# A change to a kernel

A Trainium2 kernel in raw Bass. Each change is traced through the code before it is run; then its result is given, and at the end why.

## The inputs

From the reference program:

~~~python
D_MODEL = 1024
BATCH = 1
SEQ = 256
DEPTH = 1
CHUNK = 64
EPS = 1e-6
LRU_WIDTH = D_MODEL
LRU_HEADS = 8
LRU_HEAD_DIM = LRU_WIDTH // LRU_HEADS
LRU_CONV = 4
LRU_C = 8.0
CONV_WIDTH = D_MODEL
CONV_GROUPS = 8
CONV_K = 3
N_BRANCHES = 2
IN_COLS = 2 * LRU_WIDTH + 3 * CONV_WIDTH + N_BRANCHES * D_MODEL
PEER_HEADS = 8
PEER_NKEYS = 128
PEER_N = PEER_NKEYS * PEER_NKEYS
PEER_DKEY = 256
PEER_HALF = PEER_DKEY // 2
PEER_TOPK = 16
PEER_BLOCK = 128
DEPTH_2 = 2
N_MIXERS = 4
ROPE_THETA = 500000.0
Q_BLOCK = 128
LN_EPS = 1e-5
RMS_EPS = 1e-6
MAX_POS_OFFSET = 4096
DIFF_HEADS = 8
DIFF_HEAD_DIM = 64
FOX_HEADS = 16
FOX_HEAD_DIM = 64
MLA_HEADS = 16
MLA_NOPE = 64
MLA_ROPE = 32
MLA_V = 64
MLA_Q_RANK = 384
MLA_KV_RANK = 256
MOBA_HEADS = 16
MOBA_HEAD_DIM = 64
MOBA_BLOCK = 256
MOBA_TOPK = 3
MOBA_Q_CHUNK = 32
PARTIAL_ROT = 64 // 4
D_FF = 2816
CONV_WIDTH_2 = 3
DEEPNORM_ALPHA = (2 * DEPTH_2) ** 0.25
DEEPNORM_BETA = (8 * DEPTH_2) ** -0.25
_drawn_inputs = setup_inputs
def setup_inputs(seed=0):
    out = dict(first_inputs(seed))
    for name, value in second_inputs(seed + 1).items():
        if name != "x":
            out[name + "_2"] = value
    return out
def setup_inputs(seed=0):
    import zlib
    import numpy as np
    out = dict(_drawn_inputs(seed))
    spreads = {}
    factors = {'b_a': 37.703,
     'b_x': 25.341,
     'diff_lambda_q2_2': 8.0,
     'diff_lambda_k2_2': 8.0,
     'diff_subln_g_2': 86.277,
     'ffn_conv_b_2': 8.0,
     'diff_lambda_q1_2': 64.0,
     'diff_lambda_k1_2': 8.0}
    for name, (base, spread) in spreads.items():
        noise = np.random.default_rng([zlib.crc32(name.encode()), seed]).standard_normal(out[name].shape)
        drawn = base * np.exp(spread * noise) if base else spread * noise
        out[name] = __import__('jax').numpy.asarray(drawn.astype(out[name].dtype))
    for name, factor in factors.items():
        out[name] = (out[name] * factor).astype(out[name].dtype)
    return out
~~~

## The kernel

This version passes the check below. Parts that the changes do not touch are left out, as marked.

~~~python
import math
from contextlib import ExitStack
import numpy as np
import concourse.bass as bass
from concourse import mybir
F32 = mybir.dt.float32
F32R = mybir.dt.float32r
I32 = mybir.dt.int32
U32 = mybir.dt.uint32
ALU = mybir.AluOpType
ACT = mybir.ActivationFunctionType
AX = mybir.AxisListType
SEQ, D = 256, 1024
PARTS = 128
TB = SEQ // PARTS
KC = D // PARTS
HALF = 512
EPS_RMS, EPS_LN = 1e-6, 1e-5
MIX_GROUPS = 7
HEADS, NKEYS = 8, 128
# ... lines 21 to 24 left out
SCALE = 64 ** -0.5
# ... lines 26 to 30 left out
NP = 17
IDENT, PERM, IOTA, FREQ, HSEL = 0, 128, 256, 384, 385
NCONST = 401
ROUNDS, OF_ROUND = 4, 16
EARLY = ROUNDS * OF_ROUND
PAIRS, LEAD = (NKEYS - EARLY) // 2, 3
EXTRA = 16
# ... lines 38 to 48 left out
        self.eng, self.sem, self.base, self.n = eng, sem, 0, 0
# ... lines 50 to 83 left out
class Piece:
# ... lines 85 to 91 left out
    def slot(self):
# ... lines 93 to 104 left out
        return sum(1 for n in HELD if n < self.n and n % RING == self.slot)
# ... lines 106 to 109 left out
    def done(self):
# ... lines 111 to 120 left out
def piece_u(k):
    return Piece(f"early{k // OF_ROUND}", k % OF_ROUND) if k < EARLY else Piece("inner", k - EARLY)
# ... lines 123 to 138 left out
def build(nc, x, w_mix, w_gate, w_out, w_query, keys, u_tab, v_tab, diff_qk, diff_v, diff_out,
# ... lines 140 to 142 left out
    with ctx:
        def sb(name, shape, dt=F32):
            return ctx.enter_context(nc.sbuf_tensor(name, shape, dt))
        def sem(name):
            return ctx.enter_context(nc.semaphore(name))
        routed = nc.dram_tensor("routed", (NKEYS, PARTS, ROUTED), F32, kind="Internal").ap()
        repacked = nc.dram_tensor("repacked", (PARTS, 2 * EXTRA), F32, kind="Internal").ap()
# ... lines 150 to 158 left out
        params = sb("params", [PARTS, KC * NP])
# ... lines 160 to 163 left out
        with ExitStack() as over_arena:
            def over(name, n, dt=F32R):
                return over_arena.enter_context(nc.sbuf_tensor(name, [PARTS, n], dt))
# ... lines 167 to 173 left out
        with ExitStack() as over_arena:
            def over(name, n, dt=F32R):
                return over_arena.enter_context(nc.sbuf_tensor(name, [PARTS, n], dt))
# ... lines 177 to 182 left out
        with ExitStack() as over_arena:
            def over(name, n, dt=F32R):
                return over_arena.enter_context(nc.sbuf_tensor(name, [PARTS, n], dt))
# ... lines 186 to 188 left out
        ps = ctx.enter_context(nc.psum_tensor("ps", [PARTS, 8 * HALF], F32))
        def bank(b, lo=0, n=HALF):
            return ps[:, b * HALF + lo:b * HALF + lo + n]
# ... lines 192 to 201 left out
        def cols(t, p, lo=0, n=D):
            return t[:, p.slot * D + lo:p.slot * D + lo + n]
# ... lines 204 to 224 left out
        def activations_of(j, it=0):
            return at(arena, it * (4 * SEQ) + j * SEQ, SEQ)
        def groups_until(p):
            return min(GROUPS, max(0, (p - LEAD + 1) * GROUPS // (PAIRS - LEAD - 1)))
# ... lines 229 to 240 stand in the diff
            return t[:, :].rearrange("p (c t) -> p c t", c=KC)[:, 4 * (n % 2):4 * (n % 2) + 4, n // 2 * PARTS:(n // 2 + 1) * PARTS]
        ident = consts[:, IDENT:IDENT + PARTS]
        perm = consts[:, PERM:PERM + PARTS]
        iota = consts[:, IOTA:IOTA + PARTS]
        freq = consts[:, FREQ:FREQ + 1]
        head_sel = consts[:, HSEL:HSEL + 16]
        slot_index = subln[:, :].bitcast(U32)
        slot_weight, slot_i, slot_j = (h_tok[:, SEQ * n:SEQ * (n + 1)].rearrange("p (b n) -> p b n", b=TB) for n in range(3))
        one_hot = [h_tok[:, 512 * n:512 * n + 512] for n in (1, 2)]
        one_hot_w = [[h_tok[:, (12 + u) * PARTS:(13 + u) * PARTS] for u in range(4)],
# ... lines 251 to 262 stand in the diff
        rows = part(20992, 2 * D)
        mask = part(23040, 512)
        ones256 = part(23552, SEQ)
        ones = part(23552, PARTS)
        rope = part(23808, 2 * SEQ)
# ... lines 268 to 289 left out
        idxu = part(tk + 7424, 128).bitcast(U32)
        posu = part(tk + 7552, 64).bitcast(U32)
        digit = part(tk + 7616, 64).bitcast(U32)
# ... lines 293 to 335 left out
        slot_loaded, slot_high, slot_low, slot_done = (
            [sem(f"slot_{what}{s}") for s in range(RING)] for what in ("loaded", "high", "low", "done"))
        x_loaded = [sem(f"x_loaded{b}") for b in range(TB)]
        ffn_params_loaded = sem("ffn_params_loaded")
        consts_loaded, small_loaded, params_loaded = sem("consts_loaded"), sem("small_loaded"), sem("params_loaded")
        keys_loaded, rows_loaded, pos_loaded = sem("keys_loaded"), sem("rows_loaded"), sem("pos_loaded")
        zeros_ready, zeroed = sem("zeros_ready"), sem("zeroed")
# ... lines 343 to 350 stand in the diff
        turned_high, xc_high, merged_high, coef_high = (
            sem(n) for n in ("turned_high", "xc_high", "merged_high", "coef_high"))
        xc_low, merged_low, coef_low = (sem(n) for n in ("xc_low", "merged_low", "coef_low"))
        dve_steps, act_steps = sem("dve_steps"), sem("act_steps")
        pool_ready, filler_ready = sem("pool_ready"), sem("filler_ready")
# ... lines 356 to 367 left out
        gelu_ready, coef_ready = sem("gelu_ready"), sem("coef_ready")
# ... lines 369 to 437 left out
        def _(sp):
            def load(p, src, n=D):
                if not (isinstance(p.before, int) and p.before == 0):
                    sp.wait_ge(slot_low[p.slot], p.before)
                sp.dma_start(cols(raw, p, 0, n), src).then_inc(slot_loaded[p.slot], 16)
            def pick(t, i):
                return t[i] if isinstance(i, int) else t[bass.ds(i, 1)].rearrange("o p n -> (o p) n")
            def mix_round(c):
                for g in range(MIX_GROUPS):
                    if opening(c) and g == 2:
                        sp.dma_start(lambdas, lambdas_in.partition_broadcast(PARTS)).then_inc(small_loaded, 16)
                        sp.dma_start(subln[:, :], subln_in.partition_broadcast(PARTS)).then_inc(small_loaded, 16)
                    load(Piece("mix", g, c, 8), pick(w_mix[g], c))
                load(Piece("mix", 7, c, 8), pick(w_gate, c), 2 * PARTS)
            for b in range(TB):
                sp.dma_start(h_tok[:, b * D:b * D + HALF], x[:, b, 0:HALF]).then_inc(x_loaded[b], 16)
            sp.dma_start(params[:, :], params_in).then_inc(params_loaded, 16)
            rounds(sp, KC, mix_round)
            sp.dma_start(keysT, keys).then_inc(keys_loaded, 16)
            for k in range(KC):
                load(Piece("mix_out", k), w_out[k])
            for it in range(ROUNDS):
                for q in range(4 * it, 4 * it + 4):
                    load(piece_query(q), w_query[q])
                if it == 0:
                    sp.wait_ge(h_ready, TB)
                    sp.dma_start(h_saved, h_tok[:, :]).then_inc(h_kept, 16)
                for k in range(it * OF_ROUND, (it + 1) * OF_ROUND):
                    load(piece_u(k), u_tab[k])
            by_place = repacked.rearrange("(q t) (a n) -> a t q n", t=EXTRA, a=2)
            for k in range(EARLY, NKEYS):
                if k == EARLY + 10:
                    sp.wait_ge(chosen_ready, ROUNDS)
                    for a in range(2):
# ... lines 472 to 478 stand in the diff
                    sp.dma_start(ffn_params, ffn_params_in).then_inc(ffn_params_loaded, 16)
                if j == NKEYS - 9:
                    sp.wait_ge(coef_low, NKEYS - 24)
                    sp.wait_ge(h_kept, 16)
                    sp.dma_start(h_back, h_saved).then_inc(h_back_loaded, 16)
                if j == NKEYS - 7:
                    sp.dma_start(rope[:, 0:SEQ].bitcast(I32), positions_in.partition_broadcast(PARTS)).then_inc(pos_loaded, 16)
                if j == NKEYS - 6:
                    sp.dma_start(mask, mask_in).then_inc(mask_loaded, 16)
                if j >= NKEYS - 2:
                    n = j - (NKEYS - 2)
                    sp.dma_start(fbias[:, 16 * n:16 * n + 16], forget_bias_in.rearrange("h o -> o h").partition_broadcast(PARTS)
                                 ).then_inc(bias_loaded, 16)
                load(piece_v(j, it), pick(v_tab, it * 4 + j))
                if j == 0:
                    sp.wait_ge(sel_turned, 1)
                    sp.wait_ge(group_done, GROUPS)
                    sp.wait_ge(scattered, 16 * SLOTS)
                    sp.wait_ge(scattered_extra, 16 * EXTRA)
                if j >= 4:
                    sp.wait_ge(coef_ready, it * 4 + (j - 3))
                sp.dma_start(routed_part[j % 4], pick(routed, it * 4 + j)).then_inc(routed_loaded[j % 4], 16)
            outer_steps(sp, outer_step)
            def attention_weights(kind, v_src, qk_src, out_src):
                if kind == "fox":
# ... lines 504 to 506 left out
                    sp.wait_ge(slot_low[p.slot], p.before)
                    sp.dma_start(by_head[:, :, 0:16], from_head[:, :, 0:16]).then_inc(forget_loaded, 16)
                    sp.dma_start(by_head[:, :, 16:], from_head[:, :, 0:PARTS - 16]).then_inc(slot_loaded[p.slot], 16)
# ... lines 510 to 516 left out
                def partners(n):
                    s = att_sems[0]
                    sp.wait_ge(s["qk_ready"], n + 1)
                    if n >= 1:
                        sp.wait_ge(s["rope_done"], n)
                    for lo in (0, 64):
                        for to, back in ((0, 8), (8, 0)):
                            sp.dma_start(rot[lo + to:lo + to + 8, :], qk[n % 2][lo + back:lo + back + 8, :]).then_inc(s["partners_loaded"], 16)
# ... lines 525 to 534 left out
            def ffn_weights(l):
# ... lines 536 to 542 left out
                ffn_steps(sp, step)
# ... lines 544 to 547 left out
            for n in range(2 * TB):
                sp.wait_ge(normed, 6 * 2 * TB + n + 1)
                sp.dma_start(out[:, n // 2, n % 2 * HALF:(n % 2 + 1) * HALF], h_tok[:, n * HALF:(n + 1) * HALF]).then_inc(stored, 16)
            sp.wait_ge(stored, 16 * 2 * TB)
        @block.gpsimd
        def _(pool):
# ... lines 554 to 563 left out
            second = Piece("mix", 1)
            pool.wait_ge(slot_low[0], 1)
            pool.wait_ge(slot_high[second.slot], 1)
            pool.tensor_tensor(cols(low, second), cols(raw, second), cols(high, second).bitcast(F32), ALU.subtract).then_inc(slot_low[second.slot], 1)
# ... lines 568 to 585 left out
            def scatter_extra(h):
                if h >= 1:
                    pool.wait_ge(scattered_extra, 16 * OF_HEAD * h)
                for n in range(OF_HEAD * h, OF_HEAD * (h + 1)):
                    pool.indirect_dma_start(entries, bass.IndirectOffsetOnAxis(ap=packed_index[:, n:n + 1], axis=0),
                                            packed_weight[:, n:n + 1], None, compute_op=ALU.add).then_inc(scattered_extra, 16)
            for h in range(HEADS):
# ... lines 593 to 597 left out
                if h == 5:
                    pool.wait_ge(packed_in, 16)
# ... lines 600 to 614 left out
        def _(a):
            chain = Chain(a, act_steps)
            for b in range(TB):
                a.dma_start(h_tok[:, b * D + HALF:(b + 1) * D], x[:, b, HALF:D]).then_inc(x_loaded[b], 16)
# ... lines 619 to 623 left out
            def sum_squares(k, b, centred):
# ... lines 625 to 628 left out
                bias = negmean[:, b:b + 1] if centred else 0.0
                squares_of_h = tmp if k < 2 else part(0, TB * D)
                a.activation(squares_of_h[:, b * D:(b + 1) * D], h_tok[:, b * D:(b + 1) * D], ACT.Square,
                             bias=bias, accum_out=sumsq[:, b:b + 1]).then_inc(sumsq_ready, 1)
# ... lines 633 to 639 left out
            def take_high(p, n=D):
                a.wait_ge(slot_loaded[p.slot], p.loads)
                if isinstance(p.before, int) and p.n == start_of("fox_f"):
                    a.wait_ge(forget_loaded, 16)
                if p.held is None and not (isinstance(p.before, int) and p.before == 0):
                    a.wait_ge(slot_done[p.slot], p.free)
                a.activation(w_high(p, 0, n), cols(raw, p, 0, n), ACT.Copy).then_inc(slot_high[p.slot], 1)
            def ahead(p, n=D):
                if p.n + RING < TOTAL:
                    take_high(p.later(RING), n)
            def evacuate_turned(k, quarters, gain=None):
                for n in quarters:
# ... lines 652 to 654 left out
                    else:
                        for i in range(4):
                            c = 4 * (n % 2) + i
                            ins = a.activation(turned_part(xh, n)[:, i], bank(4 + n, i * PARTS, PARTS), ACT.Copy,
                                               scale=params[:, c * NP + gain:c * NP + gain + 1])
# ... lines 660 to 666 left out
            for n in range(4):
# ... lines 668 to 670 left out
                for c in (2 * n, 2 * n + 1):
                    ins = a.activation(chunk_of(xh, c), bank(4 + n, c % 2 * SEQ, SEQ), ACT.Copy, scale=params[:, c * NP + G1:c * NP + G1 + 1])
# ... lines 673 to 676 left out
            a.activation(part(mx + 4200, KC), part(mx + 4200, KC), ACT.Exp, scale=-1.0).then_inc(lam_exp, 1)
            def take_root(n):
                a.wait_ge(m_ready, n)
                a.activation(root, msq, ACT.Sqrt, scale=0.25).then_inc(root_ready, 1)
            def merged_high_part(c):
                a.wait_ge(merged_ready, c + 1)
                a.activation(at(merged_h, c * SEQ, SEQ), at(arena, M_OUT + c * SEQ, SEQ), ACT.Copy).then_inc(merged_high, 1)
            def mix_round(c, last=False):
# ... lines 685 to 691 left out
                a.activation(vb_sb, bank(1, 0, SEQ), ACT.Copy).then_inc(vb_ready, 1)
                a.wait_ge(xc_ready, c + 1)
                if later:
                    a.wait_ge(slot_done[3], piece[7].later(-8).count)
                a.activation(chunk_of(yh, 0), xc, ACT.Copy).then_inc(xc_high, 1)
# ... lines 697 to 703 left out
                a.activation(tg, inner, ACT.Tanh, scale=GELU_C).then_inc(tg_ready, 1)
# ... lines 705 to 707 left out
                a.activation(tm, bank(4), ACT.Tanh, scale=0.5).then_inc(tm_ready, 1)
# ... lines 709 to 712 left out
                a.activation(tr, bank(5, 0, SEQ), ACT.Tanh, scale=0.5, bias=pst[:, HBA:HBA + 1])
                a.activation(ti, bank(5, SEQ, SEQ), ACT.Tanh, scale=0.5, bias=pst[:, HBX:HBX + 1]).then_inc(ri_ready, 1)
                a.wait_ge(ri_ready, c + 1)
                a.activation(tt, tr, ACT.Tanh, scale=pst[:, SP4:SP4 + 1], bias=pst[:, SP4:SP4 + 1]).then_inc(tt_ready, 1)
                a.activation(decay, tr, ACT.Exp, scale=pst[:, NSP4:NSP4 + 1],
                             bias=pst[:, NSP4:NSP4 + 1]).then_inc(decay_ready, 1)
# ... lines 719 to 731 left out
            def gelu_early(k):
                p = piece_u(k)
                a.wait_ge(slot_done[p.slot], p.done)
                a.activation(activations_of(k), bank(4 + k % 4, 0, SEQ), ACT.Gelu_apprx_tanh).then_inc(gelu_ready, 1)
            for it in range(ROUNDS):
                for q in range(4):
                    p = piece_query(4 * it + q)
                    a.wait_ge(slot_done[p.slot], p.done)
                    if it >= 1:
                        a.wait_ge(score_done, it)
                    if it >= 1 or q >= 2:
                        a.activation(qs[:, q * SEQ:(q + 1) * SEQ], bank(4 + q, 0, SEQ), ACT.Copy).then_inc(q_ready, 1)
                    ahead(p)
                for k in range(it * OF_ROUND, (it + 1) * OF_ROUND):
                    ahead(piece_u(k))
                    gelu_early(k)
                    if k % OF_ROUND == 0:
# ... lines 749 to 751 left out
                        for b in range(TB):
                            ins = a.activation(sc[it % 2][:, b * HALF:(b + 1) * HALF], bank(2 * (it % 2) + b), ACT.Copy)
# ... lines 754 to 758 left out
            def coef_high_part(j, it=0):
                a.wait_ge(coef_ready, it * 4 + (j + 1))
                if 2 <= j < NKEYS - HOLD:
                    p = piece_v(j - 2, it)
# ... lines 763 to 775 stand in the diff
                ahead(first)
                if p == PAIRS - 1:
# ... lines 778 to 794 stand in the diff
                    distance(1)
                    act_hot(0)
                    act_hot(1)
                for g in range(groups_until(p), groups_until(p + 1)):
                    a.wait_ge(group_done, g + 1)
                    if g + 2 < GROUPS:
                        distance(g + 2)
                    j = EARLY + 2 * (p + 1)
                    a.activation(group_of(g, j, NKEYS), scattered_group(g)[:, j:], ACT.Copy).then_inc(group_copied, 1)
# ... lines 804 to 814 left out
            def turned_group_high(k, g):
                a.wait_ge(turned, 4 * k + g + 1)
                a.activation(xh[:, g * HALF:(g + 1) * HALF], bank(GROUP_BANKS[g]), ACT.Copy, scale=subln_column).then_inc(turned_high, 1)
            def attention(kind, s, k_turn):
                if kind == "diff":
# ... lines 820 to 824 left out
                    a.activation(mask_r, mask, ACT.Copy)
                    a.activation(ident_r, ident, ACT.Copy).then_inc(mask_high, 1)
                if kind == "fox":
# ... lines 828 to 830 left out
                    a.activation(gate_e, gate_e, ACT.Exp, scale=-1.0).then_inc(fexp_ready, 1)
                    a.activation(ones_r, ones[0:32, :], ACT.Copy).then_inc(ones_high, 1)
                for k in range(2 if kind == "diff" else 1, KC):
                    ahead(Piece(f"{kind}_v", k))
                    if kind == "fox" and k == 3:
                        a.wait_ge(c16_ready, 1)
                        a.activation(c_rounded, c16, ACT.Copy).then_inc(c_high, 1)
                for b in range(4):
                    ins = a.activation(v_tok[:, b * HALF:(b + 1) * HALF], bank(b), ACT.Copy)
                ins.then_inc(s["v_ready"], 1)
                if kind == "diff":
                    a.wait_ge(rope_ready, 1)
                    a.activation(rot, rope, ACT.Copy, scale=0.0)
                def qk_out(it, e):
                    k_piece = Piece(f"{kind}_qk", 2 * e + 1, it, 4)
                    a.wait_ge(slot_done[k_piece.slot], k_piece.done)
                    if not opening(it):
                        a.wait_ge(s["rope_done" if kind == "diff" else "scores_done"], it * 2 + (e - 1))
                    a.activation(qk[e], bank(qk_bank(kind, it, e)), ACT.Copy).then_inc(s["qk_ready"], 1)
                def exponentials(it, e):
                    a.wait_ge(s["max_ready"], it * 2 + (e + 1))
                    for m in range(4):
                        n = keys_of(m % 2)
                        src = bank(2 * e + m // 2, m % 2 * SEQ, n) if kind == "diff" else sm[:, m * SEQ:m * SEQ + n]
                        ins = a.activation(pr[:, m * SEQ:m * SEQ + n], src, ACT.Exp,
                                           scale=SCALE, bias=nb4[:, m:m + 1], accum_out=l4[:, m:m + 1])
# ... lines 857 to 862 left out
                def result_before(it, e):
                    a.wait_ge(s["orstd_ready"], it * 2 + e)
                    for t in range(TB):
                        ins = a.activation(at(o_tok, it * 256 + (t * D + e * 128 - 128), PARTS), bank(7, t * PARTS, PARTS), ACT.Copy,
                                           scale=orstd[:, t:t + 1])
                    ins.then_inc(s["o_ready"], 1)
                def turned_probs(it, e):
                    a.wait_ge(s["turned"], it * 2 + (e + 1))
                    if kind == "diff":
                        ins = a.activation(pT[:, 0:384], bank(6, 0, 384), ACT.Copy)
                    else:
                        for m in range(2):
                            ins = a.activation(pT[:, m * 384:m * 384 + 384], bank(5 + m, 0, 384), ACT.Copy)
# ... lines 876 to 905 left out
                def pair_of_fox(it, e, last=False):
# ... lines 907 to 918 left out
                    a.activation(chunk_of(oh, n1 - 1), bank(7, 0, SEQ), ACT.Copy).then_inc(s["o_high"], 1)
# ... lines 920 to 939 left out
            def ffn(l):
                s = ffn_sems[l]
                def hidden(n, it=0, first=False):
                    e = n % 2
                    a.wait_ge(slot_done[piece_gate(l, n, it).slot], piece_gate(l, n, it).done)
                    a.activation(tiles_of(gate_sum[e]), half_of(4 + 2 * e, 1, n, it), ACT.Copy).then_inc(s["gate_half"], 1)
# ... lines 946 to 948 left out
                    a.wait_ge(slot_done[piece_up(l, n, it).slot], piece_up(l, n, it).done)
                    a.activation(tiles_of(up_sum[e]), half_of(5 + 2 * e, 1, n, it), ACT.Copy).then_inc(s["up_half"], 1)
                    ahead(piece_up(l, n, it))
                    a.wait_ge(s["hid_ready"], it * 4 + (n + 1))
                    if not first and n < FF_CHUNKS - HOLD:
                        p = piece_out(l, n - 2, it)
                        a.wait_ge(slot_done[p.slot], p.done)
                    a.activation(y_parts(n, FF_CHUNKS)[0], hid[n % 2], ACT.Copy).then_inc(s["hid_high"], 1)
# ... lines 957 to 975 left out
        def _(pe):
# ... lines 977 to 990 left out
            def project_in(p, dst, opens=False):
                pe.wait_ge(slot_low[p.slot], p.count)
                for k in range(KC):
                    if opens and k % 2 == 0:
                        pe.wait_ge(xT_ready, k // 2 + 1)
                    ins = products(dst, (cols(high, p, k * PARTS, PARTS), cols(low, p, k * PARTS, PARTS)),
                                   (chunk_of(xh, k), chunk_of(xl, k)), k == 0, k == KC - 1)
                ins.then_inc(slot_done[p.slot], 1)
            both = x_parts[:, :].rearrange("p (h k t) -> p h k t", h=2, k=KC)
            def project_in_halves(p, b):
                pe.wait_ge(slot_low[p.slot], p.count)
                for k in range(KC):
                    pe.matmul(bank(b).rearrange("p (h t) -> p h t", h=2), cols(high, p, k * PARTS, PARTS), both[:, :, k, :],
                              start=(k == 0), stop=False)
                    ins = pe.matmul(bank(b, 0, SEQ), cols(low, p, k * PARTS, PARTS), chunk_of(xh, k), start=False, stop=(k == KC - 1))
                ins.then_inc(slot_done[p.slot], 1)
            def project_in_tile(p, b, t, k_turn):
                pe.wait_ge(slot_low[p.slot], p.count)
# ... lines 1009 to 1015 left out
                if t == TB - 1:
                    ins.then_inc(slot_done[p.slot], 1)
            def project_tile(p, t, src_high, src_low, k, first, last, stop=False):
                pe.wait_ge(slot_low[p.slot], p.count)
# ... lines 1020 to 1027 left out
                for half in range(2):
                    pe.matmul(bank(2 * t + half), src_low[:, xs], w_high(p, half * HALF, HALF), start=first, stop=False)
                for half in range(2):
                    pe.matmul(bank(2 * t + half), src_high[:, xs], w_low(p, half * HALF, HALF), start=False, stop=False)
                for half in range(2):
                    ins = pe.matmul(bank(2 * t + half), src_high[:, xs], w_high(p, half * HALF, HALF), start=False, stop=stop)
                return ins
            def project_out(p, src_high, src_low, k, first, stop=False):
                for t in range(TB):
                    ins = project_tile(p, t, src_high, src_low, k, first, False, stop)
                ins.then_inc(slot_done[p.slot], 1)
            pe.wait_ge(filler_ready, 1)
            for n in range(FILLERS):
                pe.matmul(bank(n % 4, 0, HALF if n < 3 else PARTS), filler[:, 0:PARTS], filler[:, 0:HALF if n < 3 else PARTS], start=True, stop=True)
# ... lines 1042 to 1050 left out
            def mix_round(c):
# ... lines 1052 to 1055 left out
                for g, (dst, free) in enumerate(dsts):
                    if later and free is not None:
                        pe.wait_ge(free, c)
                    project_in(Piece("mix", g, c, 8), dst, opens=(opening(c) and g == 0))
                gate = Piece("mix", 7, c, 8)
                pe.wait_ge(xc_low, c + 1)
                pe.wait_ge(slot_low[gate.slot], gate.count)
# ... lines 1063 to 1067 left out
                ins.then_inc(slot_done[gate.slot], 1)
# ... lines 1069 to 1092 left out
            for it in range(ROUNDS):
                for q in range(0 if it else 2, 4):
                    if it >= 1:
                        pe.wait_ge(gelu_ready, it * OF_ROUND - 3 + q)
                    project_in(piece_query(4 * it + q), bank(4 + q, 0, SEQ))
                for k in range(it * OF_ROUND, (it + 1) * OF_ROUND):
                    if k % OF_ROUND < 4:
                        query_copied(it, k % OF_ROUND)
                    else:
                        pe.wait_ge(gelu_ready, k - 3)
                    project_in(piece_u(k), bank(4 + k % 4, 0, SEQ))
# ... lines 1104 to 1112 left out
                        ins.then_inc(score_done, 1)
            for p in range(PAIRS):
                if p == LEAD - 1:
                    pe.wait_ge(sc_ready, ROUNDS - 1)
                    pe.wait_ge(chosen_ready, ROUNDS)
# ... lines 1118 to 1138 stand in the diff
                pe.wait_ge(coef_low, it * 4 + (j + 1))
                if j < NKEYS - HOLD:
# ... lines 1141 to 1146 stand in the diff
                    turn(h_tok, 2, (0, 1))
                project_tile(piece_v(j), 1, *y_parts(j, NKEYS), 0, first=False, last=(j == NKEYS - 1))
            def values_of_diff():
                p = [Piece("diff_v", k) for k in range(KC)]
                pe.wait_ge(xT_ready, 4 * 2 + 1)
# ... lines 1152 to 1157 left out
                for k in range(4):
                    project_tile(p[k], 1, xh, xl, k, k == 0, False).then_inc(slot_done[p[k].slot], 1)
# ... lines 1160 to 1162 left out
            def forget_high(t):
                p = Piece("fox_f", 0)
                pe.wait_ge(slot_high[p.slot], p.count)
# ... lines 1166 to 1169 left out
            def forget_low():
                p = Piece("fox_f", 0)
                pe.wait_ge(slot_low[p.slot], p.count)
                for k in range(KC):
                    ins = pe.matmul(bank(5, 0, SEQ)[0:32, :], w_low(p, k * PARTS, 32), chunk_of(xh, k), start=False, stop=(k == KC - 1))
                ins.then_inc(slot_done[p.slot], 1)
            def values_of_fox():
# ... lines 1177 to 1188 left out
                for k in range(3):
# ... lines 1190 to 1193 left out
                    project_tile(p[k], 1, xh, xl, k, k == 0, False).then_inc(slot_done[p[k].slot], 1)
# ... lines 1195 to 1206 left out
            def attention(kind, s, k_turn):
# ... lines 1208 to 1211 left out
                def project(it, e, n):
                    project_in(Piece(f"{kind}_qk", 2 * e + n, it, 4), bank(qk_bank(kind, it, e), n * SEQ, SEQ))
# ... lines 1214 to 1251 left out
                def output(k, t):
# ... lines 1253 to 1262 left out
                    if t == 1 and p.held is None:
                        ins.then_inc(slot_done[p.slot], 1)
# ... lines 1265 to 1396 left out
        def _(v):
            chain = Chain(v, dve_steps)
            link = chain.link
            def take_low(p, n=D):
                v.wait_ge(slot_high[p.slot], p.count)
                v.tensor_tensor(w_low(p, 0, n), cols(raw, p, 0, n), w_high(p, 0, n).bitcast(F32), ALU.subtract
                                ).then_inc(slot_low[p.slot], 1)
            def ahead(p, n=D):
                if p.n + RING < TOTAL:
                    take_low(p.later(RING), n)
# ... lines 1407 to 1436 left out
            def scale(k, b, quarters=None):
# ... lines 1438 to 1523 left out
            def mix_round(c, last=False):
# ... lines 1525 to 1527 left out
                v.tensor_copy(pst, at(params, c * NP, NP)).then_inc(pst_ready, 1)
                v.wait_ge(pst_ready, c + 1)
                piece = [Piece("mix", g, c, 8) for g in range(8)]
                v.wait_ge(slot_done[0], piece[0].count)
# ... lines 1532 to 1555 left out
                v.wait_ge(slot_done[3], piece[3].count)
# ... lines 1557 to 1588 left out
            v.tensor_reduce(lam2, pairs, AX.X, ALU.add).then_inc(lamdot_ready, 1)
# ... lines 1590 to 1627 left out
            for q in range(2):
                p = piece_query(q)
                v.wait_ge(slot_done[p.slot], p.done)
                v.tensor_reduce(tiles_of(qs[:, q * SEQ:(q + 1) * SEQ]), by_tile_and_half(4 + q).rearrange("p t h n -> p t n h"),
                                AX.X, ALU.add).then_inc(q_summed, 1)
# ... lines 1633 to 1650 left out
            for it in range(ROUNDS):
# ... lines 1652 to 1721 left out
                for n, (by, op) in enumerate(((4, ALU.logical_shift_right), (15, ALU.bitwise_and))):
# ... lines 1723 to 1731 left out
                    chain.step(v.tensor_reduce((slot_i, slot_j)[n][:, :, heads], by_place, AX.X, ALU.add))
# ... lines 1733 to 1737 left out
                link(v.tensor_reduce(sums.rearrange("p (b h) -> p b h", b=TB), weights4, AX.X, ALU.add))
# ... lines 1739 to 1757 left out
                y_high, y_low = y_parts(j, NKEYS)
                low_of(y_low, activations_of(j, it), y_high).then_inc(coef_low, 1)
            iota4 = iota.unsqueeze(1).to_broadcast([PARTS, 4, PARTS])
            def one_hots(g):
# ... lines 1762 to 1768 stand in the diff
            for p in range(PAIRS):
                if p == LEAD - 1:
                    v.wait_ge(sel_ready, 2)
                    one_hots(0)
                    v.wait_ge(packed_out, 32)
                    one_hots(1)
                if p == PAIRS - 1:
                    weigh(0)
                    weigh(1)
                ahead(piece_u(EARLY + 2 * p))
# ... lines 1779 to 1789 stand in the diff
                        one_hots(g + 2)
                    j = EARLY + 2 * (p + 1)
                    v.wait_ge(group_copied, g + 1)
                    v.tensor_tensor(group_of(g, 0, j), group_of(g, 0, j), scattered_group(g)[:, 0:j], ALU.mult).then_inc(group_weighed, 1)
            weigh(2)
# ... lines 1795 to 1802 left out
            def add_experts(b):
                for n in (2 * b, 2 * b + 1):
                    v.wait_ge(tile_done[b], 2 + n % 2 + 1)
                    cs = slice(n * HALF, (n + 1) * HALF)
                    ins = v.tensor_tensor(h_tok[:, cs], h_back[:, cs], bank(n), ALU.add)
                ins.then_inc(h_ready, 1)
            def scale_by_rows(b):
                v.wait_ge(rstd_ready, TB * 2 + b + 1)
                for n in (2 * b, 2 * b + 1):
                    h = h_tok[:, n * HALF:(n + 1) * HALF]
                    v.scalar_tensor_tensor(out=h, in0=h, scalar=rstd[:, b:b + 1], in1=rows[:, n % 2 * HALF:(n % 2 + 1) * HALF],
# ... lines 1814 to 1831 left out
            link(v.tensor_reduce(sign, perm, AX.X, ALU.add))
# ... lines 1833 to 1842 left out
            def attention(kind, s, k_turn):
                v_done = 0
                if kind == "fox":
                    v.wait_ge(mask_loaded, 16)
                    ahead(Piece("fox_v", 0))
                    v.wait_ge(slot_done[Piece("fox_f", 0).slot], Piece("fox_f", 0).done)
                    v.tensor_reduce(c16, halves(5)[0:32], AX.X, ALU.add).then_inc(forget_summed, 1)
# ... lines 1850 to 1862 left out
                    v.tensor_reduce(is_first, ident[0:32, 0:16], AX.X, ALU.add)
# ... lines 1864 to 2070 left out
def kernel(**inputs):
# ... lines 2072 to 2077 left out
    params = np.zeros((PARTS, KC, NP), np.float32)
# ... lines 2079 to 2129 left out
~~~

## The check

Each version is built for the chip and then run in the instruction-level simulator with its race detector on. The run must end, and the outputs must be finite and agree with the reference within bounds. A version can fail by a data race, a semaphore race, a deadlock, NaN or inf, wrong values, a read of memory that it has not written, or a refusal by the build. The simulator fills memory that was never written with NaN and refuses most reads of bytes that still belong to an earlier tile. The race detector takes semaphore waits and drains, with what follows from them, as order. Queue order serves between TensorE's matmuls and transposes, except in the row-tile case below; on another engine it does not order a compute instruction's write after an earlier compute instruction's read, whatever the distance. It also counts as data races, when nothing orders them, two engines on one PSUM bank and 32-partition quadrant, reads included; two matmuls from different row tiles of one tiling mode into one bank and quadrant; and two Pool instructions in which different Q7 cores both read or both write the same 16 partitions, the cores being counted from each operand's start partition. A wait on an engine's compute instruction covers its earlier compute instructions. Most reads of SBUF or PSUM bytes last written under another tensor's name are refused, padding included.

## Change 1, to the kernel above

~~~diff
--- before.py
+++ after.py
@@ -229,12 +229,16 @@
         def first_of(g):
             return PARTS - 4 * (g + 1)
         def scattered_group(g):
-            return bank(g % 4).rearrange("p (t j) -> p j t", t=4)
+            return bank(g % 3).rearrange("p (t j) -> p j t", t=4)
         def group_of(g, j, j_end):
             t = PARTS + first_of(g)
             return arena[:, :].rearrange("p (j t) -> p j t", t=SEQ)[:, j:j_end, t:t + 4]
-        def pair_bank(p, t, t_end):
-            return bank(4 + p % 4).rearrange("p (b t) -> p b t", b=2)[:, :, t:t_end]
+        def pair_halves(p, t, t_end):
+            two = ps[:, (4 + 2 * (p % 2)) * HALF:(6 + 2 * (p % 2)) * HALF]
+            return two.rearrange("p (b h t) -> p b t h", b=2, h=2)[:, :, t:t_end]
+        def routed_tokens(p, t):
+            b = 3 if p < PAIRS - 1 else 4 + 2 * ((p + 1) % 2)
+            return bank(b, 0, 2 * (SEQ - t)).rearrange("p (b t) -> p b t", b=2)
         def pair_of(p, t, t_end):
             return part((EARLY + 2 * p) * SEQ, 2 * SEQ).rearrange("p (b t) -> p b t", b=2)[:, :, t:t_end]
         def turned_part(t, n):
@@ -251,12 +255,12 @@
                      [h_tok[:, (1 + u) * PARTS:(2 + u) * PARTS] for u in range(3)] + [spare[:, PARTS:2 * PARTS]]]
         of_i, of_j = (yh[:, PARTS * n:PARTS * (n + 1)].bitcast(F32) for n in range(2))
         weight = spare[:, 0:PARTS]
-        minus_weight = params[:, 0:PARTS // 4]
+        minus_weight = params[:, 0:PARTS // 2]
         routed_part = [h_tok[:, 512 * n:512 * n + ROUTED] for n in range(4)]
         by_spread = [h_tok[:, (8 + a) * PARTS:(9 + a) * PARTS].rearrange("p (q n) -> p q n", q=SPREAD) for a in range(2)]
         extra_weight, extra_index = (t.rearrange("p q n -> p n q") for t in (by_spread[0], by_spread[1].bitcast(U32)))
-        packed_weight = params[:, 32:32 + EXTRA]
-        packed_index = params[:, 32 + EXTRA:32 + 2 * EXTRA].bitcast(U32)
+        packed_weight = params[:, 64:64 + EXTRA]
+        packed_index = params[:, 64 + EXTRA:64 + 2 * EXTRA].bitcast(U32)
         zeros = part(17408, D)
         filler = part(8192, HALF)
         tmp = part(18944, TB * D)
@@ -343,8 +347,8 @@
         scattered, sel_turned, sel_ready = sem("scattered"), sem("sel_turned"), sem("sel_ready")
         scattered_extra, packed_out, packed_in = sem("scattered_extra"), sem("packed_out"), sem("packed_in")
         one_hots_ready, act_hots_ready, distance_ready = (sem(n) for n in ("one_hots_ready", "act_hots_ready", "distance_ready"))
-        group_done, group_copied, group_weighed, pair_weighed = (
-            sem(n) for n in ("group_done", "group_copied", "group_weighed", "pair_weighed"))
+        group_done, group_copied, group_weighed, pair_summed, pair_weighed = (
+            sem(n) for n in ("group_done", "group_copied", "group_weighed", "pair_summed", "pair_weighed"))
         routed_loaded = [sem(f"routed_loaded{n}") for n in range(4)]
         stored, bias_loaded, mask_loaded = sem("stored"), sem("bias_loaded"), sem("mask_loaded")
         h_kept, h_back_loaded = sem("h_kept"), sem("h_back_loaded")
@@ -472,7 +476,7 @@
                         sp.dma_start(by_place[a], by_spread[a][0:EXTRA]).then_inc(packed_out, 16)
                 if k == EARLY + 12:
                     sp.wait_ge(packed_out, 32)
-                    sp.dma_start(params[:, 32:32 + 2 * EXTRA], repacked).then_inc(packed_in, 16)
+                    sp.dma_start(params[:, 64:64 + 2 * EXTRA], repacked).then_inc(packed_in, 16)
                 load(piece_u(k), u_tab[k])
             def outer_step(j, it):
                 if j == NKEYS - 10:
@@ -763,13 +767,18 @@
                     a.wait_ge(slot_done[p.slot], p.done)
                 a.activation(y_parts(j, NKEYS)[0], activations_of(j, it), ACT.Copy).then_inc(coef_high, 1)
             def distance(g):
-                t = first_of(g) + 3
-                a.activation(one_hot_w[g % 2][3], iota, ACT.Abs, scale=-1.0, bias=of_j[:, t:t + 1]).then_inc(distance_ready, 1)
+                for u in (2, 3):
+                    t = first_of(g) + u
+                    ins = a.activation(one_hot_w[g % 2][u], iota, ACT.Abs, scale=-1.0, bias=of_j[:, t:t + 1])
+                ins.then_inc(distance_ready, 1)
             def act_hot(g):
-                t = first_of(g) + 3
                 a.wait_ge(distance_ready, g + 1)
-                a.activation(one_hot_w[g % 2][3], one_hot_w[g % 2][3], ACT.Relu,
-                             scale=minus_weight[:, t // 4:t // 4 + 1], bias=weight[:, t:t + 1]).then_inc(act_hots_ready, 1)
+                for u in (2, 3):
+                    t = first_of(g) + u
+                    n = t // 4 * 2 + u - 2
+                    ins = a.activation(one_hot_w[g % 2][u], one_hot_w[g % 2][u], ACT.Relu,
+                                       scale=minus_weight[:, n:n + 1], bias=weight[:, t:t + 1])
+                ins.then_inc(act_hots_ready, 1)
             a.wait_ge(zeroed, 16 * ZERO_PARTS)
             for p in range(PAIRS):
                 first, second = piece_u(EARLY + 2 * p), piece_u(EARLY + 2 * p + 1)
@@ -778,17 +787,17 @@
                     coef_high_part(0)
                     coef_high_part(1)
                 t = SEQ - 4 * groups_until(p)
-                a.wait_ge(slot_done[second.slot], second.done)
-                ins = a.activation(pair_of(p, 0, t), pair_bank(p, 0, t), ACT.Gelu_apprx_tanh)
+                ahead(second)
+                a.wait_ge(pair_summed, p + 1)
+                ins = a.activation(pair_of(p, 0, t), pair_of(p, 0, t), ACT.Gelu_apprx_tanh)
                 if t < SEQ:
-                    ins = a.activation(pair_bank(p, t, SEQ), pair_bank(p, t, SEQ), ACT.Gelu_apprx_tanh)
+                    ins = a.activation(routed_tokens(p, t), routed_tokens(p, t), ACT.Gelu_apprx_tanh)
                 ins.then_inc(gelu_ready, 1)
-                ahead(second)
                 if p == LEAD - 2:
                     a.wait_ge(sel_turned, 1)
                     a.activation(yh[:, 0:2 * PARTS], bank(0, PARTS, 2 * PARTS), ACT.Copy).then_inc(sel_ready, 1)
                     a.activation(weight, bank(0, 0, PARTS), ACT.Copy).then_inc(sel_ready, 1)
-                    a.activation(minus_weight, bank(0, 0, PARTS).rearrange("p (n u) -> p n u", u=4)[:, :, 3], ACT.Copy, scale=-1.0
+                    a.activation(minus_weight.rearrange("p (n u) -> p n u", u=2), bank(0, 0, PARTS).rearrange("p (n u) -> p n u", u=4)[:, :, 2:4], ACT.Copy, scale=-1.0
                                  ).then_inc(sel_ready, 1)
                     a.wait_ge(sel_ready, 3)
                     distance(0)
@@ -1118,21 +1127,20 @@
                     for n, chosen in enumerate((slot_weight, slot_i, slot_j)):
                         ins = pe.transpose(bank(0, n * PARTS, PARTS), chosen[:, 1], ident)
                     ins.then_inc(sel_turned, 1)
-                pe.wait_ge(gelu_ready, EARLY + p - 3)
-                if p >= 4:
-                    weighed = sum(1 for n in range(p - 3) if groups_until(n))
-                    if weighed:
-                        pe.wait_ge(pair_weighed, weighed)
+                if p < 2:
+                    pe.wait_ge(gelu_ready, EARLY - 2 + 2 * p)
+                else:
+                    pe.wait_ge(pair_summed, p - 1)
                 for half in range(2):
-                    project_in(piece_u(EARLY + 2 * p + half), bank(4 + p % 4, half * SEQ, SEQ))
+                    project_in_halves(piece_u(EARLY + 2 * p + half), 4 + 2 * (p % 2) + half)
                 for g in range(groups_until(p), groups_until(p + 1)):
                     pe.wait_ge(one_hots_ready, g + 1)
                     pe.wait_ge(act_hots_ready, g + 1)
-                    if g >= 4:
-                        pe.wait_ge(group_weighed, g - 3)
-                        pe.wait_ge(group_copied, g - 3)
+                    if g >= 3:
+                        pe.wait_ge(group_weighed, g - 2)
+                        pe.wait_ge(group_copied, g - 2)
                     for u in range(4):
-                        ins = pe.matmul(bank(g % 4, u * PARTS, PARTS), one_hot[g % 2][:, u * PARTS:(u + 1) * PARTS],
+                        ins = pe.matmul(bank(g % 3, u * PARTS, PARTS), one_hot[g % 2][:, u * PARTS:(u + 1) * PARTS],
                                         one_hot_w[g % 2][u], start=True, stop=True)
                     ins.then_inc(group_done, 1)
             def outer_step(j, it):
@@ -1141,6 +1149,7 @@
                     project_out(piece_v(j, it), *y_parts(j, NKEYS), 0, first=(j == 0))
                 else:
                     project_tile(piece_v(j), 0, *y_parts(j, NKEYS), 0, first=False, last=(j == NKEYS - 1))
+            pe.wait_ge(pair_weighed, PAIRS - LEAD - 1)
             outer_steps(pe, outer_step)
             for j in range(NKEYS - HOLD, NKEYS):
                 if j == NKEYS - 1:
@@ -1762,7 +1771,7 @@
                 t = first_of(g)
                 v.tensor_tensor(one_hot[g % 2].rearrange("p (t i) -> p t i", t=4),
                                 of_i[:, t:t + 4].unsqueeze(2).to_broadcast([PARTS, 4, PARTS]), iota4, ALU.is_equal)
-                for u in range(3):
+                for u in range(2):
                     ins = v.tensor_scalar(one_hot_w[g % 2][u], iota, of_j[:, t + u:t + u + 1],
                                           weight[:, t + u:t + u + 1], ALU.is_equal, ALU.mult)
                 ins.then_inc(one_hots_ready, 1)
@@ -1779,11 +1788,19 @@
                 if p == PAIRS - 1:
                     coef_low_part(0)
                     coef_low_part(1)
+                second = piece_u(EARLY + 2 * p + 1)
+                t = SEQ - 4 * groups_until(p)
+                v.wait_ge(slot_done[second.slot], second.done)
+                ins = v.tensor_reduce(pair_of(p, 0, t), pair_halves(p, 0, t), AX.X, ALU.add)
+                if t < SEQ:
+                    if p > LEAD:
+                        v.wait_ge(pair_weighed, p - LEAD)
+                    ins = v.tensor_reduce(routed_tokens(p, t), pair_halves(p, t, SEQ), AX.X, ALU.add)
+                ins.then_inc(pair_summed, 1)
+                ahead(second)
                 v.wait_ge(gelu_ready, EARLY + p + 1)
-                t = SEQ - 4 * groups_until(p)
                 if t < SEQ:
-                    v.tensor_tensor(pair_of(p, t, SEQ), pair_of(p, t, SEQ), pair_bank(p, t, SEQ), ALU.mult).then_inc(pair_weighed, 1)
-                ahead(piece_u(EARLY + 2 * p + 1))
+                    v.tensor_tensor(pair_of(p, t, SEQ), pair_of(p, t, SEQ), routed_tokens(p, t), ALU.mult).then_inc(pair_weighed, 1)
                 for g in range(groups_until(p), groups_until(p + 1)):
                     v.wait_ge(group_done, g + 1)
                     if g + 2 < GROUPS:
~~~

### Trace

1. Hunks, in order.
   - Groups move from `bank(g % 4)` to `bank(g % 3)`. `pair_bank` gives way to `pair_halves` (two banks per pair, 4,5 or 6,7) and `routed_tokens` (bank 3, or bank 4 for the last pair).
   - `minus_weight` grows to `params[:, 0:64]`; `packed_weight` and `packed_index` move to columns 64..95.
   - New semaphore `pair_summed`; the `packed_in` DMA target moves.
   - `distance` and `act_hot` on ScalarE now cover u = 2 and 3.
   - ScalarE pair loop: `ahead(second)` comes earlier, a wait on `pair_summed` is added, and gelu runs in place.
   - TensorE pair loop: new waits, `project_in_halves`, groups mod 3.
   - TensorE waits on `pair_weighed` before the outer steps.
   - VectorE one-hots cover u = 0, 1; VectorE reduces each pair before the gelu.

2. Constants: `PAIRS` = (128-64)//2 = 32 and `LEAD` = 3. `first_of(g)` = 128-4(g+1) implies 32 groups. `groups_until(p)` is 0 at p=2, 1 at p=3, 2 at p=4, 30 at p=29, 32 at p=30 and 31. So t = 256 through p=2, 252 at p=3, 128 at p=30 and 31. Group 0 is issued at p=2; groups 30 and 31 at p=29.

3. Are banks 4..7 free when a pair opens them? p=0 waits `gelu_ready` ≥ 62, covering k=60 (bank 4) and k=61 (bank 5). p=1 waits for 64, covering k=62, 63 in banks 6, 7. p=2 waits `pair_summed` ≥ 1, the reduces of p=0; p=31 waits for 30, those of p=29, also on banks 6, 7. The increment sits on the last reduce and covers the earlier one. The removed `pair_weighed` wait protected routed products in these banks, which now live in bank 3.

4. Does `project_in_halves` give the same sum? Its first matmul writes 512 columns, high weights times x-high and x-low; the second adds low weights times x-high to columns 0..255. `start` at k=0 clears the bank once, so the second matmul adds. This is one group per bank. `pair_halves` views 1024 columns as (b h t) with b stride 512, h stride 256, reduced over h: shape [128, 2, t, 2] to [128, 2, t]. The three product terms return. The definition of `x_parts` is left out; the name `both` and its use in an unchanged helper fit (xh, xl).

5. Operand legality: each reduce has one PSUM input, with output to SBUF or fp32 PSUM. The Trainium skill's PSUM page allows VectorE 4-byte writes there and at most one PSUM tensor input. The product reads one SBUF and one PSUM tensor. `routed_tokens` spans at most 2·128 = 256 columns, inside one bank.

6. Bank 3, first trips. Its earlier use visible here is score round it=3, b=1, copied out by ScalarE before VectorE's last selection round. At p=3 VectorE writes bank 3, bumps `pair_summed` to 4; ScalarE waits for 4, runs gelu in place, bumps `gelu_ready` to 68; VectorE waits for 64+3+1 = 68, multiplies, bumps `pair_weighed` to 1. At p=4 VectorE waits `pair_weighed` ≥ 1 before rewriting, which orders its write after its own earlier read. ScalarE's next write waits on `pair_summed` 5, behind that. No two engines touch bank 3 at once.

7. Last trip: p=31 gives 4+2·(32%2) = bank 4, while its halves are in 6, 7. Bank 4 was read by VectorE's p=30 reduce. The wait at p=31 is `pair_weighed` ≥ 28, and p=3..30 gives exactly 28; that product follows the p=30 reduce. Outer steps write banks 0..3, and TensorE first waits `PAIRS - LEAD - 1` = 28, so p=30's use of bank 3 is over. Later `turn(h_tok, ...)` comes after VectorE's final adds. Closed.

8. Groups on three banks: group 3 reuses bank 0, waiting `group_weighed` ≥ 1 and `group_copied` ≥ 1, both group 0. Group 31 in bank 1 waits for 29, group 28. At p=29, group 30 needs group 27 and group 31 needs group 28; both belong to earlier pairs, so no cycle. Outer writes of banks 0..2 sit behind `coef_low`, which VectorE issues at p=31 after all group products, themselves behind `group_copied`.

9. VectorE now makes the first write to `pair_of`. Does it strike `zeros = part(17408, D)` while DMAs read it? ScalarE waits on `zeroed`; VectorE does not. Pair p starts at 16384+512p, so p=0 and p=1 fill 16384..17407 and p=2 begins at 17408. Before p=2 VectorE has waited `gelu_ready` ≥ 65, an increment ScalarE makes after its `zeroed` wait. That edge closes it.

10. Selection scratch also lives in the arena, in lines left out. Could the p=0 reduce overwrite scratch that VectorE or another engine still reads? The former ScalarE write at p=0, 1 came after `slot_done` only, and VectorE's new reduce waits for the same `slot_done`, so the new write likely comes no sooner after the selection than the old one did. From p=2 VectorE has waited `sel_ready`, behind `sel_turned`, behind `chosen_ready` = `ROUNDS`. This also covers VectorE's own earlier reads.

11. In-place SBUF gelu: ScalarE reads [0,t) after `pair_summed`; VectorE reads it in group products after `gelu_ready`. ScalarE's group copies fill columns from t(p+1) up for later pairs, and the p+1 reduce writes only [0, t(p+1)). Disjoint, and the routing weights survive.

12. Reordered `ahead(second)`: ScalarE's `take_high` itself waits `slot_done` up to `p.free` for a piece that is not held, as `ahead(first)` already relies on. It precedes the `pair_summed` wait, so VectorE's later `take_low` finds `slot_high`. VectorE waits `slot_done` of second first. No cycle: the VectorE reduce needs TensorE at p, which needs the reduce of p-2.

13. ScalarE now writes `one_hot_w[1][2]` = `h_tok[:, 384:512]`, which is `slot_i[:, 1]`, and `one_hot_w[0][2]` = columns 1792..1919. At p=1 ScalarE has waited `pair_summed` 2, `sel_turned` and `sel_ready` 3, so VectorE's selection work and the TensorE transposes are past. Rewrites for g+2 follow `group_done` g+1. `act_hot` waits `distance_ready` g+1, one increment for two writes, placed on the second.

14. `minus_weight` index: n = 2(31-g)+u-2, from 62, 63 at g=0 to 0, 1 at g=31. The fill copies `[:, :, 2:4]` of 32 fours into 32 twos, so entry n holds minus weight[4·(t//4)+u]. Columns 0..63 and 64..95 are disjoint, and `params` has 8·17 = 136 columns. Is 64..95 still needed as a parameter? Gains are read over all c, and columns 0..63 were already destroyed for c = 0..3, so a later reader would already have failed; a lone late reader of those columns is not printed. The load and its scatter keep `packed_in`.

15. Correction to step 12: held pieces skip the `slot_done` wait. Held pieces visible here are the late outer ones and beyond; RING is left out, but `ahead(first)` took the same path. Total semaphores also cannot be formed; growth is one.

16. Weighing: no fault follows from the printed lines. The riskiest new access is the VectorE write of bank 3 (bank 4 at the end) amid ScalarE gelu, closed by `v.wait_ge(pair_weighed, p - LEAD)` and `pe.wait_ge(pair_weighed, PAIRS - LEAD - 1)`. The forecast is a pass, with residual doubt over unseen tenants and helper layout.

Verdict before the run: it passes the check (chance of passing: 83 in 100).

### Result

The version passed the check. It also gave the right result on a Trainium2 chip.

## Why change 1 passed

A near version failed with a data race:

~~~text
PsumBankConflict: PSUM bank conflict (core 0): PE WRITE(ps) and the earlier DVE WRITE(ps) both use PSUM bank 3, partitions 0-31, and nothing orders them: the earlier instruction is DVE instruction #1020 and engine PE is only synchronized with DVE instructions through #1017.
Prior Instruction I-12607 : DVE TensorReduce wait:S[pair_weighed]>=28 out=[dt.float32@ps_set+1536:[[4096, 128], [1, 224]]] in=[dt.float32@ps_set+3216:[[4096, 128], [512, 2], [1, 112], [256, 2]]] op=AluOpType.add axis=AxisListType.X  update:S[pair_summed]++1
[cut]
~~~

From that version to this one:

~~~diff
--- before.py
+++ after.py
@@ -237,6 +237,7 @@
             two = ps[:, (4 + 2 * (p % 2)) * HALF:(6 + 2 * (p % 2)) * HALF]
             return two.rearrange("p (b h t) -> p b t h", b=2, h=2)[:, :, t:t_end]
-        def routed_tokens(t):
-            return bank(3, 0, 2 * (SEQ - t)).rearrange("p (b t) -> p b t", b=2)
+        def routed_tokens(p, t):
+            b = 3 if p < PAIRS - 1 else 4 + 2 * ((p + 1) % 2)
+            return bank(b, 0, 2 * (SEQ - t)).rearrange("p (b t) -> p b t", b=2)
         def pair_of(p, t, t_end):
             return part((EARLY + 2 * p) * SEQ, 2 * SEQ).rearrange("p (b t) -> p b t", b=2)[:, :, t:t_end]
@@ -791,5 +792,5 @@
                 ins = a.activation(pair_of(p, 0, t), pair_of(p, 0, t), ACT.Gelu_apprx_tanh)
                 if t < SEQ:
-                    ins = a.activation(routed_tokens(t), routed_tokens(t), ACT.Gelu_apprx_tanh)
+                    ins = a.activation(routed_tokens(p, t), routed_tokens(p, t), ACT.Gelu_apprx_tanh)
                 ins.then_inc(gelu_ready, 1)
                 if p == LEAD - 2:
@@ -1149,4 +1150,5 @@
                 else:
                     project_tile(piece_v(j), 0, *y_parts(j, NKEYS), 0, first=False, last=(j == NKEYS - 1))
+            pe.wait_ge(pair_weighed, PAIRS - LEAD - 1)
             outer_steps(pe, outer_step)
             for j in range(NKEYS - HOLD, NKEYS):
@@ -1794,10 +1796,10 @@
                     if p > LEAD:
                         v.wait_ge(pair_weighed, p - LEAD)
-                    ins = v.tensor_reduce(routed_tokens(t), pair_halves(p, t, SEQ), AX.X, ALU.add)
+                    ins = v.tensor_reduce(routed_tokens(p, t), pair_halves(p, t, SEQ), AX.X, ALU.add)
                 ins.then_inc(pair_summed, 1)
                 ahead(second)
                 v.wait_ge(gelu_ready, EARLY + p + 1)
                 if t < SEQ:
-                    v.tensor_tensor(pair_of(p, t, SEQ), pair_of(p, t, SEQ), routed_tokens(t), ALU.mult).then_inc(pair_weighed, 1)
+                    v.tensor_tensor(pair_of(p, t, SEQ), pair_of(p, t, SEQ), routed_tokens(p, t), ALU.mult).then_inc(pair_weighed, 1)
                 for g in range(groups_until(p), groups_until(p + 1)):
                     v.wait_ge(group_done, g + 1)
~~~

The weak place is bank 3 at the end of the pair loop. At `p == PAIRS - 1` VectorE issues `coef_low_part(0)` and `coef_low_part(1)` before the last pair's reduces. In the near version TensorE's outer step 0 waits for `coef_low` and for its weights' `slot_low`, neither of which covers pair 31's products, so it may write banks 0..3 while pair 31 is still being reduced, put through gelu and multiplied.

The near version kept that pair's routed sums in bank 3. Its message names the reduce: wait `pair_weighed` >= 28, output at 1536 = 3·512, input at 3216 = 6·512 + 144, that is, pair 31 with t = 144. The TensorE instruction is cut; it is likely an outer product of step 0.

Here `b = 3 if p < PAIRS - 1 else 4 + 2 * ((p + 1) % 2)` puts pair 31's routed sums in bank 4, which the outer products do not use. `pe.wait_ge(pair_weighed, PAIRS - LEAD - 1)` waits for 28 products, pairs 3 to 30, so the last use of bank 3 is over before TensorE writes it.

Bank 4 is free by then: its halves belonged to pair 30, already reduced. The message and the PSUM page of the Trainium skill give the rule: two engines on one bank and quadrant need an order.

The trace in hindsight. The forecast was right. Step 7 decided it: bank 4 for the last pair and 28 products before the outer steps.

Step 2, "32 groups", is false: the near message's 112 tokens per half make 28, so `groups_until(p)` is p-2 from p=2 to p=30, 27 at p=29 and 28 at p=30 and 31. Its "t = 128 at p=30 and 31" should be 144. Step 5's "2·128 = 256" is 224. Step 8's "Group 31" does not exist; at p=29 only group 27 is issued, in bank 0, waiting for 25. Step 14's "0, 1 at g=31" should be 8, 9 at g=27.

Step 7's "after VectorE's final adds" is false: `turn(h_tok, 2, (0, 1))` precedes tile 1's last product, so `add_experts(1)` follows it.

Step 10's "after `slot_done` only" overlooks the `zeroed` wait that ScalarE makes before the loop, which step 9 uses.

Step 2 guessed the left-out `GROUPS`. Steps 4, 10, 14 and 15 leaned on left-out lines; the pass settles their doubts in the simulator.

To carry over. When a pipeline's intermediate moves into a PSUM bank that the next phase reuses, check whether that phase's start signal is issued before the last trip finishes with the bank. Then count the wait that covers the earlier trips.
